# A change to a kernel

A Trainium2 kernel in raw Bass. Each change is traced through the code before it is run; then its result is given, and at the end why.

## The inputs

From the reference program:

~~~python
D_MODEL = 1024
BATCH = 1
SEQ = 256
DEPTH = 1
PLE_DIM = 256
D_FF = 2816
FFN_RES_WEIGHT = 0.5
NORM_EPS = 1e-6
Q_BLOCK = 128
MLA_HEADS = 8
MLA_NOPE = 64
MLA_ROPE = 32
MLA_QK = MLA_NOPE + MLA_ROPE
MLA_V = 64
Q_LORA = 384
KV_LORA = 256
ROPE_BASE = 10000.0
SB_HEADS = 8
SB_HEAD_DIM = 64
SB_WIDTH = SB_HEADS * SB_HEAD_DIM
MLA_WIDTH = MLA_HEADS * MLA_V
COL_CQ = Q_LORA
COL_CKV = KV_LORA
COL_KROPE = MLA_ROPE
COL_SB = 3 * SB_WIDTH
COL_GATES = 2 * D_MODEL
IN_COLS = COL_CQ + COL_CKV + COL_KROPE + COL_SB + COL_GATES
SPLITS = list(np.cumsum([COL_CQ, COL_CKV, COL_KROPE, COL_SB])[:])
DEPTH_2 = 2
N_A_LAYERS = DEPTH_2 // 2
N_B_LAYERS = DEPTH_2 - N_A_LAYERS
N_HEADS = 16
HEAD_DIM = 64
N_KV_GROUPS = 4
HEADS_PER_GROUP = N_HEADS // N_KV_GROUPS
D_FF_2 = 4 * D_MODEL
CONV_WIDTH = 3
CMP_BLOCK = 32
CMP_STRIDE = 16
SEL_BLOCK = 64
SEL_TOP_N = 16
WINDOW = 512
PHI_HIDDEN = 256
N_BUCKETS = 32
MAX_DISTANCE = 128
EPS = 1e-6
NEG_INF = -1e30
FORCED_SCORE = 1e9
def setup_inputs(seed=0):
    out = dict(first_inputs(seed))
    for name, value in second_inputs(seed + 1).items():
        if name != "x":
            out[name + "_2"] = value
    return out
def setup_inputs(seed=0):
    import zlib
    import numpy as np
    out = dict(_drawn_inputs(seed))
    spreads = {}
    factors = {'ffn1_norm': 5.319,
     'mix_norm': 4.787,
     'q_latent_norm': 8.0,
     'kv_latent_norm': 8.0,
     'q_head_norm': 8.0,
     'k_head_norm': 8.0,
     'ffn2_norm': 16.116,
     'ple_norm': 200.0,
     'kv_norm_2': 10.466,
     'cmp_pe_k_2': 200.0,
     'cmp_pe_v_2': 155.781,
     'rel_bias_2': 9.742,
     'norm_mix_2': 3.404,
     'norm_mlp_2': 8.0,
     'p': 5.334,
     'w_ple_gate': 7.445,
     'w_ple_proj': 5.198}
    for name, (base, spread) in spreads.items():
        noise = np.random.default_rng([zlib.crc32(name.encode()), seed]).standard_normal(out[name].shape)
        drawn = base * np.exp(spread * noise) if base else spread * noise
        out[name] = __import__('jax').numpy.asarray(drawn.astype(out[name].dtype))
    for name, factor in factors.items():
        out[name] = (out[name] * factor).astype(out[name].dtype)
    return out
~~~

## The kernel

This version passes the check below. Parts that the changes do not touch are left out, as marked.

~~~python
from contextlib import ExitStack
import numpy as np
import concourse.bass as bass
from concourse import mybir
F32 = mybir.dt.float32
F32R = mybir.dt.float32r
BF16 = mybir.dt.bfloat16
I32 = mybir.dt.int32
ALU = mybir.AluOpType
ACT = mybir.ActivationFunctionType
AX = mybir.AxisListType
P = 128
S = 256
D = 1024
KT = D // P
# ... lines 16 to 21 left out
HEADS, NOPE, ROPE = 8, 64, 32
# ... lines 23 to 31 left out
_sizes = [("ffn1", FF + FF // 2), ("latent", 3), ("sb_q", 2), ("sb_k", 2), ("sb_v", 2), ("q_up", 2),
          ("kv_up", 1), ("gates", 8), ("branch", 4), ("w_out", 4), ("ffn2", FF + FF // 2),
# ... lines 34 to 36 left out
C, _at = {}, 0
for _name, _n in _sizes:
    C[_name] = _at
# ... lines 40 to 62 left out
_const = [("ident", 128), ("tri", 128), ("sb_neg", 384), ("mla_neg", 256), ("bucket", 384),
          ("pick", 63), ("pick_two", 63), ("of_keys", 128), ("inv_freq", 1), ("turn", 1), ("shift", 1),
          ("sign", 1), ("has_any", 1)]
CN, _at = {}, 0
for _name, _n in _const:
    CN[_name] = _at
    _at += _n
N_CONST = _at
# ... lines 71 to 91 left out
DRAIN = {"latent": 0, "sb": 3, "gates": 7, "conv": 15}
# ... lines 93 to 96 left out
        self.eng, self.sem, self.n = eng, sem, 0
# ... lines 98 to 102 left out
    def done(self, ins):
        self.inc(ins)
        self.wait()
def program(nc, x_t, p_t, positions, weights, small, consts, rel_bias, bias_rows, bias_skew, out):
    with ExitStack() as ctx:
        def sb(name, shape, dt=F32):
            return ctx.enter_context(nc.sbuf_tensor(name, shape, dt))
        def sem(name):
            return ctx.enter_context(nc.semaphore(name))
        bank = ctx.enter_context(nc.psum_tensor("bank", [P, 8, 512], F32))
        raw = sb("raw", [P, RING, CH])
        w_hl = sb("w_hl", [P, RING, 2, CH], F32R)
        w_hi, w_lo = w_hl[:, :, 0, :], w_hl[:, :, 1, :]
        h = sb("h", [P, KT, S])
        x_at = nc.sbuf_base
        x_hl = sb("x_hl", [P, KT, 2, S], F32R)
        nsa_t = nc.alloc_sbuf_tensor_at("nsa_t", [P, 2, 2, 768], F32, offset=x_at)
        nsa_p = nc.alloc_sbuf_tensor_at("nsa_p", [P, 2, S], F32, offset=x_at + 2 * 2 * 768 * 4)
        out_g = nc.alloc_sbuf_tensor_at("out_g", [P, KT, S], F32, offset=x_at)
        over = nc.sbuf_base
        gate_or_bias = sb("gate_or_bias", [P, 16, S])
        heads = sb("heads", [P, 16, S])
        f_at = nc.sbuf_base
        x_f, y_f = sb("x_f", [P, KT, S]), sb("y_f", [P, KT, S])
        blk_k = nc.alloc_sbuf_tensor_at("blk_k", [P, 16, 2, 64], F32R, offset=f_at)
        sb_odd = [nc.alloc_sbuf_tensor_at(f"sb_odd{i}", [P, 2, S], F32, offset=nc.sbuf_base + (5 + 2 * i) * 2 * S * 4)
                  for i in range(2)]
        y_hl = sb("y_hl", [P, KT, 2, S], F32R)
        hidden = nc.alloc_sbuf_tensor_at("hidden", [P, 2 * MF, 2, S], F32R, offset=over)
        second = sb("second", [P, 2, 2, S])
        x_h, x_l = x_hl[:, :, 0, :], x_hl[:, :, 1, :]
# ... lines 134 to 141 stand in the diff
        t_m = sb("t_m", [P, S])
        sv = sb("sv", [P, 2, 512])
        mv = sb("mv", [P, 2, 512])
        par = sb("par", [P, N_SMALL])
        con = sb("con", [P, N_CONST])
        ones = sb("ones", [P, P])
        zeros = sb("zeros", [P, 512], BF16)
        relb = sb("relb", [33, 16])
        bias_1d = sb("bias_1d", [16, 384])
        pos_i, rope_tab = sb("pos_i", [P, S], I32), sb("rope_tab", [P, 2, S])
        v_pad = sb("v_pad", [P, 2, S + 2])
        stat = sb("stat", [P, 96])
        raw_landed = [sem(f"raw_landed{i}") for i in range(RING)]
        hi_split, lo_split, chunk_used = sem("hi_split"), sem("lo_split"), sem("chunk_used")
        first_hi, first_lo = sem("first_hi"), sem("first_lo")
        half_hi = sem("half_hi")
        x_in, first_in = [sem(f"x_in{j}") for j in range(2)], sem("first_in")
        gain_in, small_in, con_in, relb_in, pos_in, p_in = (
            sem("gain_in"), sem("small_in"), sem("con_in"), sem("relb_in"), sem("pos_in"), sem("p_in"))
        setup = sem("setup")
        sq_ready, ss_ready, ms_ready, r0_ready = sem("sq_ready"), sem("ss_ready"), sem("ms_ready"), sem("r0_ready")
        op_hi, op_lo = sem("op_hi"), sem("op_lo")
        second_out, sig_in = sem("second_out"), sem("sig_in")
        ffn_sig, hid_full, hid_hi, hid_lo = sem("ffn_sig"), sem("hid_full"), sem("hid_hi"), sem("hid_lo")
        acc_ready, h_upd, drained = sem("acc_ready"), sem("h_upd"), sem("drained")
        dve_step, act_step = sem("dve_step"), sem("act_step")
        ab_ready, sum_ready, r_ready, rt_mm, conv_full = (
            sem("ab_ready"), sem("sum_ready"), sem("r_ready"), sem("rt_mm"), sem("conv_full"))
        rope_ang, rope_sin = sem("rope_ang"), sem("rope_sin")
        sv_done, qk_raw, ss_head = sem("sv_done"), sem("qk_raw"), sem("ss_head")
        rq_mm, rq_done = sem("rq_mm"), sem("rq_done")
        r_head, bc_ready, normed, k_raw, kr_ready, kr_done = (
            sem("r_head"), sem("bc_ready"), sem("normed"), sem("k_raw"), sem("kr_ready"), sem("kr_done"))
        m_scores, m_max, m_exp, m_prob, m_pt, m_ptc, m_pv = (
            sem("m_scores"), sem("m_max"), sem("m_exp"), sem("m_prob"), sem("m_pt"), sem("m_ptc"), sem("m_pv"))
        s_z, s_abs, s_min, s_ln, s_l, s_e, s_x, s_a, s_pv = (
# ... lines 178 to 183 stand in the diff
        bias_mm = sem("bias_mm")
        gates_done, ple_raw, g_raw = sem("gates_done"), sem("ple_raw"), sem("g_raw")
        kv_done, blk_ready = sem("kv_done"), sem("blk_ready")
        phi_t = sem("phi_t")
        phi_sig, phi_hid, phi_mm, cmp_done = sem("phi_sig"), sem("phi_hid"), sem("phi_mm"), sem("cmp_done")
        q_done, g_sig = sem("q_done"), sem("g_sig")
        n_rec, n_fac, n_own_done, n_far_done = sem("n_rec"), sem("n_fac"), sem("n_own_done"), sem("n_far_done")
        n_last = sem("n_last")
        phi_low, phi_full, g_low = sem("phi_low"), sem("phi_full"), sem("g_low")
        n_near, n_ptx, g_tr, v_done = sem("n_near"), sem("n_ptx"), sem("g_tr"), sem("v_done")
        c_scores, c_sub, c_exp, c_prob, c_pt, c_ptc = (
            sem("c_scores"), sem("c_sub"), sem("c_exp"), sem("c_prob"), sem("c_pt"), sem("c_ptc"))
        n_scores, n_max, n_exp, n_pt, n_ptc, n_ptd, n_pv = (
            sem("n_scores"), sem("n_max"), sem("n_exp"), sem("n_pt"), sem("n_ptc"), sem("n_ptd"),
            sem("n_pv"))
        y_ready, stored, gained = sem("y_ready"), sem("stored"), sem("gained")
        def col(name, i=0, n=1):
            return par[:, SM[name] + i:SM[name] + i + n]
        def cst(name, n, i=0):
            return con[:, CN[name] + i:CN[name] + i + n]
        ident = cst("ident", P)
        flat = lambda t: t[:, :, :].rearrange("p a b -> p (a b)")
        x_flat, sq_flat, y_flat = flat(x_f), flat(sq), flat(y_f)
        x_hlf = x_hl[:, :, :, :].rearrange("p a b c -> p (a b c)")
        x_hf, x_lf = x_hlf[:, 0:KT * S], x_hlf[:, KT * S:2 * KT * S]
        by_l = lambda ap: ap.rearrange("p (l n) -> p l n", l=16)
        phi_second, phi_sum = second[0:60, 0, :, :], second[0:60, 1, :, :]
        two = lambda ap: ap.rearrange("p (a b) -> p a b", a=2)
        r_two = r_sb[:, :].rearrange("p (a b) -> p a b", a=1).to_broadcast([P, 2, S])
        m_p = [x_flat[:, 384 * i:384 * i + 384] for i in range(2)]
# ... lines 214 to 219 stand in the diff
        k_cmp = mv[:, 1, 0:64].rearrange("p (j e n) -> p j e n", j=2, e=2)
        nsa_g = mv[:, 1, 64:160].rearrange("p (a b) -> p a b", a=2)
        cmp_hid = sv[:, 0, 0:240].rearrange("p (w k n) -> p w k n", w=2, k=2)
        phi_h = sv[0:60, 1, :].rearrange("p (w n) -> p w n", w=2)
        second_flat = second[:, :, :, :].rearrange("p a b c -> p (a b c)")
        n_far = [x_flat[:, 0:1024], x_flat[:, 1024:2048], second_flat]
        n_own = [flat(t_ab), flat(hid_f), flat(nsa_p)]
        n_stat = [stat[:, 32 * i:32 * i + 32].rearrange("p (m q e b) -> p m q e b", m=4, q=2, e=2)
                  for i in range(3)]
        c_p = y_flat[:, 0:1024].rearrange("p (q t g n) -> p q t g n", q=2, t=4, g=4)
        c_t = y_flat[:, 1024:2048]
        c_n = (NVALID0, NCMP)
        k_rs, kr_cos, kr_sin = t_ab[:, 0, :], hid_f[64:128, 0, :], hid_f[64:128, 1, :]
        q_mult, lat_sq = second[:, 0, 0, :], second[:, 0, 1, :]
        rope_keys, rope_query = rope_tab[:, 0, :], rope_tab[:, 1, :]
        z_bank = (1, 3)
        sb_q, sb_k = y_f[:, 0:4, :], y_f[:, 4:8, :]
        gate = gate_or_bias
        lat_raw = heads[:, 0:5, :]
        n_q, n_ks, n_kw, n_vs, n_vw = heads[:, 0:8, :], heads[:, 8:10, :], heads[:, 10:12, :], heads[:, 12:14, :], heads[:, 14:16, :]
        def gate_parts(s):
# ... lines 241 to 246 left out
        def n_scaled(eng, t, q):
            ap, n = (n_own[t % 3], 128) if q == 0 else (n_far[t % 3], 256)
            ap = ap.rearrange("p (e b n) -> p e b n", e=2, b=2)
            fac = n_stat[t % 3][:, 3, q, :, :].rearrange("p e (b n) -> p e b n", n=1).to_broadcast([P, 2, 2, n])
            return eng.tensor_tensor(ap, ap, fac, ALU.mult)
        key_bank = (4, 5, 2, 3)
        gate_ends = {1: 1, 2: 2, 3: 3, 5: 4, 6: 5, 7: 6}
# ... lines 254 to 257 left out
        def _(sp):
# ... lines 259 to 266 left out
            sp.dma_start(con[:, :], consts).then_inc(con_in, 16)
# ... lines 268 to 278 left out
        def _(pool):
            for n, (t, value) in enumerate(((ones[:, :], 1.0), (zeros[:, :], 0.0), (v_pad[:, :, :], 0.0),
                                            (relb[32:33, :], NEG), (rope_query[0:64, :], 1.0))):
                if n >= 1:
                    pool.wait_ge(setup, n)
                nc.gpsimd.memset(t, value).then_inc(setup, 1)
            pool.wait_ge(setup, 5)
            def low(stage):
                b = HID[stage]
                for j in range(UPS[stage]):
# ... lines 289 to 293 left out
                    nc.gpsimd.tensor_tensor(hidden[:, at, 1, :], src, hidden[:, at, 0, :].bitcast(F32),
                                            ALU.subtract).then_inc(hid_lo, 1)
# ... lines 296 to 303 left out
            pool.dma_start(bass.AP(tensor=bias_skew, offset=0, ap=[[P * SKEW, G_HEADS], [SKEW, P], [1, LINE]]),
                           bass.AP(tensor=bias_rows, offset=0, ap=[[LINE, G_HEADS], [0, P], [1, LINE]])
                           ).then_inc(bias_out, 16)
            pool.wait_ge(bias_out, 32)
            pool.wait_ge(m_pv, 2 * HEADS)
# ... lines 309 to 313 left out
            toeplitz = bass.AP(tensor=bias_skew, offset=P - 1, ap=[[LINE, P], [P * SKEW, G_HEADS], [1, S]])
# ... lines 315 to 317 left out
            nc.gpsimd.memset(blk_k[:, :, :, 60:64].bitcast(F32), 0.0).then_inc(setup, 1)
            nc.gpsimd.memset(blk_v[:, :, :, 60:64].bitcast(F32), 0.0).then_inc(setup, 1)
            pool.wait_ge(op_lo, PC["blk_v"] + 1)
            nc.gpsimd.memset(v_cmp, 0.0).then_inc(setup, 1)
            nc.gpsimd.memset(y_flat[:, 0:1024], 0.0).then_inc(setup, 1)
# ... lines 323 to 328 left out
        def _(act):
            st = Steps(act, act_step)
            def split(c, s, turn):
# ... lines 332 to 335 left out
                nc.scalar.activation(dst, src, ACT.Copy).then_inc(hi_split, 1)
            def nxt(c):
                if c + RING < N_CHUNKS:
                    act.wait_ge(chunk_used, c + 1)
                    split(c + RING, c % RING, (c + RING) // RING + 1)
# ... lines 341 to 347 left out
            def hi(dst, src, full_sem=None, full_value=None, free=None):
# ... lines 349 to 352 left out
                nc.scalar.activation(dst, src, ACT.Copy).then_inc(op_hi, 1)
            def gained_hi(dst, src, name, a, b):
                for t in range(a, b):
                    ins = nc.scalar.activation(dst[:, t - a, :], src[:, t - a, :], ACT.Copy, scale=col(name, t))
# ... lines 357 to 380 left out
            def second_half(stage, n, dst, src):
                nc.scalar.activation(dst, src, ACT.Copy).then_inc(second_out, 1)
            def ups(stage):
                c0, b, e0 = C[stage], HID[stage], 0 if stage == "ffn1" else FF
                for j in range(UPS[stage]):
# ... lines 386 to 392 left out
                    if stage in ("ffn1", "ffn2"):
# ... lines 394 to 398 left out
                        nc.scalar.activation(hidden[:, j, 0, :], hid_f[:, 0, :], ACT.Copy).then_inc(hid_hi, 1)
                    else:
                        act.wait_ge(hid_full, b + j + 1)
                        nc.scalar.activation(hidden[:, 2 * j:2 * j + 2, 0, :], hid_f[:, :, :],
                                             ACT.Copy).then_inc(hid_hi, 1)
# ... lines 404 to 431 left out
            def gained_out(o):
                nc.scalar.activation(out_g[:, o, :], h[:, o, :], ACT.Copy, scale=col("final", o)).then_inc(gained, 1)
            nc.scalar.preload_act_table_set("natural_log_exp_and_others")
            for half in range(2):
# ... lines 436 to 444 left out
                for q in range(2 * half, 2 * half + 2):
                    a = slice(512 * q, 512 * q + 512)
                    nc.scalar.activation(w_hi[:, 0, a], raw[:, 0, a], ACT.Copy).then_inc(first_hi if q < 3 else hi_split, 1)
            act.wait_ge(raw_landed[1], 16)
            for q in range(2):
                a = slice(1024 * q, 1024 * q + 1024)
                nc.scalar.activation(w_hi[:, 1, a], raw[:, 1, a], ACT.Copy).then_inc(first_hi if q < 1 else hi_split, 1)
# ... lines 452 to 475 left out
            rsqrt("c_q")
            rsqrt("c_kv", load=False)
            nxt(C["sb_v"])
            act.wait_ge(rope_ang, 1)
            nc.scalar.activation(rope_keys, rope_keys, ACT.Sin).then_inc(rope_sin, 1)
            nc.scalar.preload_act_table_set("natural_log_exp_and_others")
            nxt(C["sb_v"] + 1)
            for j in range(2):
                act.wait_ge(chunk_used, C["q_up"] + j + 1)
                for t in range(2):
                    hd = 4 * j + 2 * t
                    nc.scalar.activation(sq[:, hd:hd + 2, :], two(bank[:, 2 - 2 * j + t, :]),
                                         ACT.Square).then_inc(sq_ready, 1)
                nxt(C["q_up"] + j)
            act.wait_ge(k_raw, 1)
            for t in range(2):
                nc.scalar.activation(x_f[:, 2 * t:2 * t + 2, :], two(bank[:, 4 + t, :]), ACT.Square).then_inc(sq_ready, 1)
            act.wait_ge(kr_ready, 1)
            nc.scalar.activation(heads[64:128, 8:16, :],
                                 kr_cos.rearrange("p (a b) -> p a b", a=1).to_broadcast([64, 8, S]),
                                 ACT.Copy).then_inc(kr_done, 1)
# ... lines 497 to 502 stand in the diff
                    c = slice(0, 128) if q == 0 else slice(128, 384)
                    o = 4 * (hd % 2) + q
                    nc.scalar.activation(m_p[hd % 2][:, c], m_p[hd % 2][:, c], ACT.Exp, scale=q_scale[:, q, hd:hd + 1],
                                         bias=stat[:, 8 + o:9 + o], accum_out=stat[:, 16 + o:17 + o]).then_inc(m_exp, 1)
            for hd in range(HEADS + 1):
                if hd < HEADS:
                    act.wait_ge(s_z, hd + 1)
                    if hd >= 1:
                        act.wait_ge(s_l, hd)
                    nc.scalar.activation(s_t1, bank[:, z_bank[hd % 2], 0:384], ACT.Abs).then_inc(s_abs, 1)
                    act.wait_ge(s_abs, hd + 1)
                    st.done(nc.scalar.activation(s_t1, s_t1, ACT.Exp, scale=-1.0))
                    nc.scalar.activation(s_t2, s_t1, ACT.Ln, bias=1.0).then_inc(s_ln, 1)
                    m_front(hd)
                if hd >= 1:
                    act.wait_ge(s_x, hd)
                    nc.scalar.activation(s_p[(hd - 1) % 2], s_p[(hd - 1) % 2], ACT.Exp).then_inc(s_a, 1)
                    act.wait_ge(m_pt, hd)
# ... lines 521 to 526 stand in the diff
                    t = hd // 2 - 1
                    act.wait_ge(m_pv, 2 * hd)
                    hi(y_h[:, t:8:4, :], two(bank[:, 4 + t % 2, :]), s_pv, hd)
            nxt(C["gates"] + 7)
            act.wait_ge(drained, DRAIN["gates"] + 8)
            for j in range(4):
                nc.scalar.activation(gate[:, 4 * j:4 * j + 4, :], gate[:, 4 * j:4 * j + 4, :],
                                     ACT.Sigmoid).then_inc(gates_done, 1)
            for half in range(2):
                nxt(C["branch"] + 2 * half)
                for j in range(2 * half, 2 * half + 2):
                    hi(x_h[:, 2 * j:2 * j + 2, :], x_f[:, 2 * j:2 * j + 2, :], merged_done, j + 1)
                nxt(C["branch"] + 2 * half + 1)
            w = C["w_out"]
            norm("ffn2", y_h, C["branch"] + 4, (w, w + 1, w + 2), w + 3)
            hi(x_h[:, 0:2, :], heads[:, 0:2, :], p_in, 16)
            ups("ffn2")
            downs("ffn2", "ple", y_h)
            for j in range(4):
                act.wait_ge(ple_raw, j + 1)
                g = y_f[:, 2 * j:2 * j + 2, :]
                nc.scalar.activation(g, g, ACT.Sigmoid).then_inc(ple_sig, 1)
# ... lines 549 to 560 left out
            def conv_turn(i):
# ... lines 562 to 565 left out
                nc.scalar.activation(y_h[:, bass.ds(i * 2, 2), :], y_f[:, bass.ds(i * 2, 2), :], ACT.Copy).then_inc(op_hi, 1)
# ... lines 567 to 584 left out
            nc.scalar.activation(second[0:48, 0, 0, :], bank[64:112, 2, 0:S], ACT.Copy).then_inc(g_low, 1)
# ... lines 586 to 592 left out
            def phi_gate(w):
                act.wait_ge(chunk_used, PHI[2 * w + 1] + 1)
                nc.scalar.activation(phi_second[:, w, :], bank[64:124, PHI_BANK[w], 0:256], ACT.Copy).then_inc(phi_low, 1)
# ... lines 596 to 605 left out
            for half in range(2):
                a = slice(1024 * half, 1024 * half + 1024)
                nc.scalar.activation(w_hi[:, c % RING, a], raw[:, c % RING, a], ACT.Copy).then_inc(
# ... lines 609 to 622 left out
            def n_copies(t):
# ... lines 624 to 626 left out
                nc.scalar.activation(nsa_t[:, t % 2, 0, 0:512], bank[:, 5, :], ACT.Copy).then_inc(n_ptc, 1)
                if t % 2 == 0:
                    act.wait_ge(n_pt, 2 * t + 2)
                    nc.scalar.activation(nsa_t[:, t % 2, :, 512:768], two(bank[:, 7, :]), ACT.Copy).then_inc(n_ptx, 1)
            def v_in(w):
                act.wait_ge(chunk_used, C["v_att"] + w + 1)
                for t in range(2):
                    nc.scalar.activation((n_vs, n_vw)[w][:, t, :], bank[:, 6 + w, t * 256:t * 256 + 256], ACT.Copy,
# ... lines 635 to 647 left out
            for t in range(2, PAIRS + 2):
# ... lines 649 to 655 left out
                if t == 2:
                    act.wait_ge(c_pt, 1)
                    nc.scalar.activation(c_t[:, 512:1024], bank[:, 1, :], ACT.Copy).then_inc(c_ptc, 1)
# ... lines 659 to 667 left out
        def _(dve):
            st = Steps(dve, dve_step)
            V = nc.vector
            def split(s, count):
                dve.wait_ge(hi_split, count)
                V.tensor_tensor(w_lo[:, s, :], raw[:, s, :], w_hi[:, s, :].bitcast(F32), ALU.subtract).then_inc(lo_split, 1)
            def nxt(c):
                if c + RING == C["nsa_gate"]:
                    g_hi, g_lo, g_raw_ = gate_parts(c % RING)
                    dve.wait_ge(hi_split, c + RING + 1)
                    V.tensor_tensor(g_lo, g_raw_, g_hi.bitcast(F32), ALU.subtract).then_inc(lo_split, 1)
                elif c + RING < N_CHUNKS:
                    split(c % RING, c + RING + 1)
# ... lines 681 to 686 left out
            def lo(dst, src, hi_part):
                made[0] += 1
                dve.wait_ge(op_hi, made[0])
                V.tensor_tensor(dst, src, hi_part.bitcast(F32), ALU.subtract).then_inc(op_lo, 1)
# ... lines 691 to 707 left out
            def gained_lo(dst, src, hi_part, name, a, b):
                made[0] += 1
                dve.wait_ge(op_hi, made[0])
                for t in range(a, b):
                    ins = V.scalar_tensor_tensor(out=dst[:, t - a, :], in0=src[:, t - a, :], scalar=col(name, t),
                                                 in1=hi_part[:, t - a, :].bitcast(F32), op0=ALU.mult,
                                                 op1=ALU.subtract)
# ... lines 715 to 805 left out
            def angles():
# ... lines 807 to 816 left out
                st.done(V.tensor_scalar(a, a, cst("inv_freq", 1), None, ALU.mult))
                st.done(V.tensor_scalar(n, a, float(1.0 / two_pi), cst("turn", 1), ALU.mult, ALU.add))
                st.done(V.tensor_scalar(n, n, 12582912.0, None, ALU.add))
                st.done(V.tensor_scalar(n, n, 12582912.0, None, ALU.subtract))
# ... lines 821 to 823 left out
                st.done(V.tensor_scalar(tab, tab, cst("shift", 1), None, ALU.add))
                V.tensor_scalar(tab, tab, pi, -pi, ALU.min, ALU.max).then_inc(rope_ang, 1)
            def rope_tables():
                dve.wait_ge(rope_sin, 1)
                st.done(V.tensor_scalar(rope_keys, rope_keys, cst("sign", 1), None, ALU.mult))
                dve.wait_ge(setup, 5)
# ... lines 830 to 845 left out
            for half in range(2):
# ... lines 847 to 849 left out
                for q in range(2 * half, 2 * half + 2):
# ... lines 851 to 855 left out
                    V.tensor_tensor(w_lo[:, 0, a], raw[:, 0, a], w_hi[:, 0, a].bitcast(F32),
                                    ALU.subtract).then_inc(first_lo if q < 3 else lo_split, 1)
            for q in range(2):
# ... lines 859 to 863 left out
                V.tensor_tensor(w_lo[:, 1, a], raw[:, 1, a], w_hi[:, 1, a].bitcast(F32),
                                ALU.subtract).then_inc(first_lo if q < 1 else lo_split, 1)
# ... lines 866 to 922 left out
            for j in range(2):
                dve.wait_ge(chunk_used, C["q_up"] + j + 1)
                for t in range(2):
                    hd = 4 * j + 2 * t
                    dve.wait_ge(sq_ready, SQ["head"] + 2 * j + t + 2)
                    V.tensor_tensor(heads[:, hd:hd + 2, :], two(bank[:, 2 - 2 * j + t, :]),
                                    q_mult.rearrange("p (a b) -> p a b", a=1).to_broadcast([P, 2, S]),
# ... lines 930 to 935 left out
            def keys_in(t):
                b = two(bank[:, 4 + t, :])
                dve.wait_ge(sq_ready, SQ["head"] + t + 6)
                for e in range(2):
                    k = heads[0:NOPE, 8 + 4 * t + e:8 + 4 * t + e + 3:2, :]
                    rows = slice(64 * e, 64 * e + 64)
                    lat = r_lat[rows, 1:2, :].to_broadcast([64, 2, S])
# ... lines 943 to 948 left out
            keys_in(0)
            newton("head", t_b[:, :], r_head)
            keys_in(1)
            dve.wait_ge(rq_mm, 1)
            r_q = bank[:, 0, 0:S].rearrange("p (t g i) -> p t i g", t=2, g=4)[:, :, 0:4, 0:2]
            for dst, factor_of_q in ((q_scale, float(QK) ** -0.5), (q_minus, -float(QK) ** -0.5)):
                V.tensor_scalar(dst.rearrange("p t (i g) -> p t i g", g=2), r_q, factor_of_q, None,
                                ALU.mult).then_inc(rq_done, 1)
            dve.wait_ge(kr_done, 1)
            for p in range(2):
                normed_keys(p)
            dve.wait_ge(chunk_used, C["kv_up"] + 1)
            for t in range(2):
                V.tensor_scalar(mv[:, t, :], bank[:, 2 + t, :], r_tok[:, 1, t:t + 1], None, ALU.mult).then_inc(qk_raw, 1)
            for p in range(2, 4):
                normed_keys(p)
            def gate_raw(j):
                dve.wait_ge(chunk_used, C["gates"] + j + 1)
                V.tensor_tensor(gate[:, 2 * j:2 * j + 2, :], two(bank[:, 6 + j % 2, :]), r_two,
                                ALU.mult).then_inc(drained, 1)
            def gates_in(j):
# ... lines 970 to 975 stand in the diff
                    dve.wait_ge(s_z, hd + 1)
                    dve.wait_ge(s_abs, hd + 1)
                    V.tensor_scalar(s_m, bank[:, z_bank[hd % 2], 0:384], -1.0, 0.0, ALU.mult, ALU.min).then_inc(s_min, 1)
                    dve.wait_ge(m_scores, hd + 1)
                    mp = m_p[hd % 2]
                    if hd >= 2:
                        dve.wait_ge(m_pt, hd - 1)
                    for q in range(2):
                        c = slice(0, 128) if q == 0 else slice(128, 384)
                        neg = cst("mla_neg", 128, 128) if q == 0 else cst("mla_neg", 256)
                        st.inc(V.tensor_tensor_reduce(mp[:, c], bank[:, 0, c], neg, 1.0, -3e38, ALU.add, ALU.max,
                                                      stat[:, o + q:o + q + 1]))
                    st.wait()
                    V.tensor_tensor(stat[:, 8 + o:10 + o], stat[:, o:o + 2], q_minus[:, :, hd],
                                    ALU.mult).then_inc(m_max, 1)
                if hd >= 1:
                    dve.wait_ge(s_e, hd)
                    if hd >= 3:
                        dve.wait_ge(s_pv, hd - 2)
                    V.tensor_tensor(s_p[(hd - 1) % 2], bank[:, z_bank[(hd - 1) % 2], 0:384], cst("sb_neg", 384), ALU.add).then_inc(s_x, 1)
                if hd < HEADS:
                    dve.wait_ge(s_ln, hd + 1)
                    dve.wait_ge(s_min, hd + 1)
                    if hd >= 1:
# ... lines 1000 to 1021 stand in the diff
            gates_in(7)
            dve.wait_ge(gates_done, 4)
            mla = (hid_f, sq[:, 2:4, :])
            for half in range(2):
                c = C["branch"] + 2 * half
                if half == 1:
                    dve.wait_ge(merged_done, 2)
                dve.wait_ge(chunk_used, c + 1)
                for t in range(2):
                    j = 2 * half + t
                    st.inc(V.tensor_tensor(mla[t][:, :, :], two(bank[:, 4 * half + t, :]), gate[:, 2 * j:2 * j + 2, :],
                                           ALU.mult))
                nxt(c)
                dve.wait_ge(chunk_used, c + 2)
                for t in range(2):
                    j = 2 * half + t
                    sbr = sq[:, 4 * t:4 * t + 2, :]
                    st.done(V.tensor_tensor(sbr, two(bank[:, 4 * half + 2 + t, :]), gate[:, 8 + 2 * j:10 + 2 * j, :],
                                            ALU.mult))
                    V.tensor_tensor(x_f[:, 2 * j:2 * j + 2, :], mla[t][:, :, :], sbr, ALU.add).then_inc(merged_done, 1)
                for j in range(2 * half, 2 * half + 2):
# ... lines 1043 to 1075 left out
            def conv_turn(i):
                st.n = i * 8 + n
                for j in range(2):
                    dve.wait_ge(chunk_used, i * 3 + (c0 + j + 1))
                    st.done(V.tensor_tensor(t_ab[:, j, :], bank[:, TURN + j, 0:S], t_m[:, :], ALU.mult))
                    V.tensor_tensor(v_pad[:, j, 2:S + 2], t_ab[:, j, :], bank[:, TURN + j, S:2 * S],
                                    ALU.mult).then_inc(drained, 1)
                    dve.wait_ge(drained, i * 3 + (DRAIN["conv"] + j + 1))
                    for k in range(3):
                        tap = 2 - k
                        w = par[:, bass.ds(i * 2 + (SM["conv_w"] + 8 * tap + j), 1)]
                        src = v_pad[:, j, tap:tap + S]
# ... lines 1088 to 1100 left out
                V.tensor_tensor(y_l[:, bass.ds(i * 2, 2), :], y_f[:, bass.ds(i * 2, 2), :],
                                y_h[:, bass.ds(i * 2, 2), :].bitcast(F32), ALU.subtract).then_inc(op_lo, 1)
# ... lines 1103 to 1119 left out
            def blocks(w, halves):
                dve.wait_ge(kv_done, w + 1)
                pe = col("pe_k" if w == 0 else "pe_v", 0, 16)
                for half in halves:
                    for e in range(2):
# ... lines 1125 to 1127 left out
                        V.tensor_tensor(dst[:, :, e:4:2, :], src[:, :, :, half:half + NCMP],
                                        pe[rows, :].rearrange("p (l a n) -> p l a n", a=1, n=1).to_broadcast(
# ... lines 1130 to 1166 left out
            st.done(V.tensor_scalar(g0, g0, cst("has_any", 1), None, ALU.mult))
# ... lines 1168 to 1179 left out
            for half in range(2):
# ... lines 1181 to 1185 left out
                ins = V.tensor_tensor(w_lo[:, c % RING, a], raw[:, c % RING, a], w_hi[:, c % RING, a].bitcast(F32),
                                      ALU.subtract)
# ... lines 1188 to 1233 left out
            dve.wait_ge(setup, 8)
# ... lines 1235 to 1244 left out
            dve.wait_ge(setup, 9)
            for q in range(2):
# ... lines 1247 to 1252 left out
                mx = c_max[:, q, :].rearrange("p (t g n) -> p t g n", t=4, n=1).to_broadcast([P, 4, 4, c_n[q]])
                V.tensor_tensor(c, c, mx, ALU.subtract).then_inc(c_sub, 1)
# ... lines 1255 to 1261 left out
            for q in range(2):
# ... lines 1263 to 1265 left out
                fac = c_fac[:, q, :].rearrange("p (t g n) -> p t g n", t=4, n=1).to_broadcast([P, 4, 4, c_n[q]])
# ... lines 1267 to 1302 left out
        def _(pe):
            mm = nc.tensor.matmul
            def product(out_, s, c, m, x, start, stop, **kw):
                mm(out_, w_hi[:, s, c:c + m], x[:, 0, :], start=start, stop=False, **kw)
                mm(out_, w_hi[:, s, c:c + m], x[:, 1, :], start=False, stop=False, **kw)
                return mm(out_, w_lo[:, s, c:c + m], x[:, 0, :], start=False, stop=stop, **kw)
            def wide(out_, s, c, m, x, start, stop):
                kw = dict(skip_group_check=True)
                mm(out_, w_hi[:, s, c:c + m], x, start=start, stop=False, **kw)
                return mm(out_[:, 0:S], w_lo[:, s, c:c + m], x[:, 0, :], start=False, stop=stop, **kw)
# ... lines 1313 to 1378 left out
            def tokens(s, bk, width, kts, x, base, first, last_):
                for t in range(2):
                    for n, k in enumerate(kts):
# ... lines 1382 to 1386 left out
                        kw = dict(skip_group_check=True)
                        mm(o, a, wh, start=first and n == 0, stop=False, **kw)
                        mm(o, a, wl, start=False, stop=False, **kw)
                        ins = mm(o, b, wh, start=False, stop=last_ and n == len(kts) - 1, **kw)
                return ins
            def sum_squares(count, bk=SUMS, tile=0):
                pe.wait_ge(sum_ready, count)
                mm(bank[:, bk, 0:S], ones[:, :], sq[:, tile, :], start=True, stop=True).then_inc(ss_ready, 1)
# ... lines 1395 to 1440 left out
            pe.wait_ge(setup, 4)
# ... lines 1442 to 1448 left out
            mm(bank[0:16, 6, 0:384], relb[:, :], con[0:33, CN["bucket"]:CN["bucket"] + 384], start=True,
# ... lines 1450 to 1465 left out
            for j in range(2):
# ... lines 1467 to 1470 left out
                for hh in range(4):
                    o = bank[:, 2 - 2 * j + hh // 2, (hh % 2) * S:(hh % 2) * S + S]
                    for k in range(3):
                        last = product(o, s, k * 512 + hh * P, P, y_hl[:, k, :, :], k == 0, k == 2)
                last.then_inc(chunk_used, 1)
            arrived(C["kv_up"] + 1)
            s = C["kv_up"] % RING
            for t in range(4):
                for k in range(2):
                    last = product(bank[:, 4 + t // 2, (t % 2) * S:(t % 2) * S + S], s, k * D + t * P, P, y_hl[:, 3 + k, :, :], k == 0, k == 1)
            last.then_inc(k_raw, 1)
            kw = dict(skip_group_check=True)
            for hd in range(8):
# ... lines 1484 to 1486 left out
                mm(bank[rows, SUMS, 0:S], cst("pick", 32, 31 - hd // 2), sq[:, hd, :], start=hd < 2, stop=hd >= 6, **kw)
            pe.wait_ge(sq_ready, SQ["head"] + 7)
            for o in range(4):
                rows = slice(64 + 32 * (o % 2), 96 + 32 * (o % 2))
                mm(bank[rows, SUMS, 0:S], cst("pick_two", 32, 31 - 2 * (o // 2)), x_f[:, o, :], start=o < 2, stop=o >= 2, **kw)
            mm(bank[:, SUMS, S:2 * S], con[64:96, CN["of_keys"]:CN["of_keys"] + P], x_f[64:96, 4, :], start=True,
               stop=True, **kw).then_inc(ss_ready, 1)
            pe.wait_ge(qk_raw, 2)
            tokens(s, lambda t: bank[:, 2 + t, :], 512, (3, 4), y_hl, [512, D + 512], True,
                   True).then_inc(chunk_used, 1)
            def gate_steps(a, b):
                for n in range(a, b):
                    u, k = n // KT, n % KT
                    j, t = u // 2, u % 2
                    c = C["gates"] + j
                    if t == 0 and k == 0:
# ... lines 1503 to 1505 left out
                        if j >= 2:
                            pe.wait_ge(drained, DRAIN["gates"] + j - 1)
# ... lines 1508 to 1510 left out
            def key_factors(first):
                for e in range(2):
                    for p in (first, first + 1):
                        at = 64 + 32 * (p % 2)
                        one = CN["ident"] + at + 2 * (p // 2) + e
                        row = con[at:at + 32, one:one + 1].to_broadcast([32, P])
                        ins = mm(bank[:, key_bank[p], e * S:e * S + S], row, t_b[at:at + 32, :], start=True, stop=True, **kw)
# ... lines 1518 to 1528 left out
            for hd in range(HEADS + 1):
                if hd < HEADS:
                    if hd == 1:
                        pe.wait_ge(normed, 4)
                    if hd >= 2:
                        pe.wait_ge(s_x, hd - 1)
                    z = bank[:, z_bank[hd % 2], :]
                    k = sb_k[:, hd // 2, :]
                    q = sb_q[:, hd // 2, :] if hd % 2 == 0 else sb_odd[hd // 4][:, hd // 2 % 2, :]
                    mm(z[:, 0:256], k[:, 0:128], q, start=True, stop=False, **kw)
                    mm(z[:, 256:384], k[:, 128:256], q[:, 128:256], start=False, stop=False, **kw).then_inc(s_z, 1)
                    if hd >= 1:
                        pe.wait_ge(m_max, hd)
                    q, k = heads[:, hd, :], heads[:, 8 + hd, :]
                    mm(bank[:, 0, 0:128], q[:, 0:128], k[:, 0:128], start=True, stop=True)
                    mm(bank[:, 0, 128:384], q[:, 128:256], k, start=True, stop=True).then_inc(m_scores, 1)
                if hd == 0:
                    pe.wait_ge(qk_raw, 10)
                    key_factors(2)
                    gate_steps(16, 32)
                if hd >= 1:
                    g = hd - 1
# ... lines 1551 to 1558 stand in the diff
                    mp, b2 = m_p[g % 2], bank[:, 2, :]
                    for blk in range(3):
                        ins = nc.tensor.transpose(b2[:, blk * P:blk * P + P], mp[:, blk * P:blk * P + P], ident)
                    ins.then_inc(m_pt, 1)
                    gate_steps(gate_at[g], gate_at[g + 1])
                    cols = slice(g * 64, g * 64 + 64)
                    ob = 4 + g // 2 % 2
                    pe.wait_ge(m_ptc, g + 1)
                    if g >= 4 and g % 2 == 0:
                        pe.wait_ge(op_lo, PC["o"] + g // 2 - 1)
                    pe.wait_ge(s_a, g + 1)
                    om, mt = bank[r, ob, 0:S], m_t[g % 2]
                    os, sp_ = bank[64 - 64 * (g % 2):128 - 64 * (g % 2), ob, S:2 * S], s_p[g % 2]
                    mm(om, mv[:, 0, cols], mt[:, 0:256], start=True, stop=False, **kw)
                    mm(os, sv[:, 0, cols], sp_[:, 0:256], start=True, stop=False, **kw)
                    mm(om[:, 128:256], mv[:, 1, cols], mt[:, 256:384], start=False, stop=True, **kw).then_inc(m_pv, 2)
                    mm(os[:, 128:256], sv[:, 1, cols], sp_[:, 256:384], start=False, stop=True, **kw).then_inc(s_pv, 1)
            gate_steps(124, 128)
            for half in range(2):
                for w in range(2):
                    c = C["branch"] + 2 * half + w
                    arrived(c + 1)
                    pe.wait_ge(op_lo, PC["o"] + 4)
                    for o in range(4):
                        dst = bank[:, 4 * half + 2 * w + o // 2, (o % 2) * S:(o % 2) * S + S]
                        for k in range(4):
                            last = product(dst, c % RING, k * 512 + o * P, P, y_hl[:, 4 * w + k, :, :], k == 0, k == 3)
# ... lines 1586 to 1591 left out
            feed_forward("ffn2", y_hl, 5)
            pe.wait_ge(h_upd, UPD["ple"] - KT + 6)
            project("ple_gate0", [0], y_hl, "ple")
# ... lines 1595 to 1601 left out
            for j in range(1, 4):
# ... lines 1603 to 1605 left out
                pair(PLE_GATE[j] % RING, j, y_hl).then_inc(chunk_used, 1)
# ... lines 1607 to 1616 left out
            two_pairs(c, (0, 1), y_hl, "conv", 3)
            for j in range(2, 4):
                arrived(c + j + 1)
                pair((c + j) % RING, j, y_hl).then_inc(chunk_used, 1)
# ... lines 1621 to 1629 left out
            kw = dict(skip_group_check=True)
            def query(j):
                c = NSA_Q[j]
                arrived(c + 1)
                pair(c % RING, NSA_Q_BANK[j], y_hl, "mix1" if j == 0 else None).then_inc(chunk_used, 1)
            def n_score(t):
# ... lines 1636 to 1638 left out
                def piece(e, o, tok, keys):
                    r = slice(64 * e, 64 * e + 64)
                    return mm(o, n_q[r, t, tok], heads[r, keys[0], keys[1]], start=True, stop=True, **kw)
# ... lines 1642 to 1669 left out
            def n_out(t):
# ... lines 1671 to 1675 left out
                for part in range(5):
                    for e in range(2):
# ... lines 1678 to 1681 left out
                        if part == 0:
                            mm(o, n_vs[:, 0, cols], nt[:, 0:256], start=True, stop=False, **kw)
                        elif part == 1:
                            mm(o, n_vw[:, 0, cols], nt[:, 256:512], start=False, stop=False, **kw)
                        elif part == 2:
                            mm(o, v_cmp[:, cols], c_t[:, (t % 4) * S:(t % 4) * S + S], start=False, stop=False, **kw)
                        elif part == 3:
                            mm(o[:, 128:256], n_vs[:, 1, cols], nt[:, 512:640], start=False, stop=False, **kw)
                        else:
                            ins = mm(o[:, 128:256], n_vw[:, 1, cols], nt[:, 640:768], start=False, stop=True, **kw)
# ... lines 1692 to 1703 left out
            for t in range(2):
                ins = T(bank[:, 5, 48 * t:48 * t + 48], t_a[0:48, P * t:P * t + P],
                        con[0:48, CN["ident"]:CN["ident"] + 48])
# ... lines 1707 to 1719 left out
            pe.wait_ge(setup, 7)
# ... lines 1721 to 1725 left out
            for w in range(2):
                pe.wait_ge(phi_hid, w + 1)
                for k in range(2):
                    at = 120 * w + 60 * k
                    ins = T(bank[:, 0, at:at + 60], phi_h[:, w, P * k:P * k + P], con[0:60, CN["ident"]:CN["ident"] + 60])
# ... lines 1731 to 1734 left out
            for g in range(4):
                e = g % 2
                for k in range(2):
                    at = 256 + (g // 2) * 16
                    mm(bank[64 * e:64 * e + 64, 0, at:at + NCMP],
                       col("phi_k2", k * 64, 64), cmp_hid[:, 0, k, g * NCMP:(g + 1) * NCMP],
                       start=k == 0, stop=k == 1, **kw)
            for g in range(4):
                for k in range(2):
                    ins = mm(bank[32 * g:32 * g + NCMP, 0, 320:384], cmp_hid[:, 1, k, g * NCMP:(g + 1) * NCMP],
                             col("phi_v2", k * 64, 64), start=k == 0, stop=k == 1, **kw)
# ... lines 1746 to 1763 left out
            def out_piece(j, p):
# ... lines 1765 to 1768 left out
                for t in range(2):
                    for k in range(KT // n * p, KT // n * (p + 1)):
                        last = product(bank[:, NSA_OUT_BANKS[j], t * S:(t + 1) * S], c % RING, k * 256 + t * P, P,
                                       y_hl[:, k, :, :], k == 0 and t == 0, k == KT - 1, skip_group_check=True)
# ... lines 1773 to 1803 left out
            for j in range(2, 4):
                c = C["nsa_out"] + j
                arrived(c + 1)
                pair(c % RING, NSA_OUT_BANKS[j], y_hl).then_inc(chunk_used, 1)
            feed_forward("mlp1", x_hl, 10)
            pe.wait_ge(sum_ready, 11)
            mm(bank[:, SUMS, 0:S], ones[:, :], sq[:, 0, :], start=True, stop=False)
# ... lines 1811 to 1813 left out
            mm(bank[:, SUMS, 0:S], ones[:, :], sq[:, KT - 1, :], start=False, stop=True).then_inc(ss_ready, 1)
NSA_ORDER = [(2 * (t // 4) + e) * 4 + t % 4 for t in range(8) for e in range(2)]
def make_constants():
    c = np.zeros((P, N_CONST), np.float32)
    def put(name, a, row=0):
        c[row:row + a.shape[0], CN[name]:CN[name] + a.shape[1]] = a
    i, j = np.arange(P)[:, None], np.arange(P)[None, :]
    put("ident", np.eye(P, dtype=np.float32))
    put("tri", (i >= j).astype(np.float32))
# ... lines 1823 to 1848 left out
def pack_weights(w):
# ... lines 1850 to 1880 left out
    q = w["w_q_up"][0].reshape(384, HEADS, QK)
# ... lines 1882 to 1970 left out
~~~

## The check

Each version is built for the chip and then run in the instruction-level simulator with its race detector on. The run must end, and the outputs must be finite and agree with the reference within bounds. A version can fail by a data race, a semaphore race, a deadlock, NaN or inf, wrong values, a read of memory that it has not written, or a refusal by the build. The simulator fills memory that was never written with NaN and refuses most reads of bytes that still belong to an earlier tile.

## Change 1, to the kernel above

~~~diff
--- before.py
+++ after.py
@@ -134,8 +134,10 @@
         y_h, y_l = y_hl[:, :, 0, :], y_hl[:, :, 1, :]
         blk_v = nc.alloc_sbuf_tensor_at("blk_v", [P, 16, 2, 64], F32R, offset=nc.sbuf_base)
         sq = sb("sq", [P, KT, S])
+        lo_ones = nc.alloc_sbuf_tensor_at("lo_ones", [P, 512], F32R, offset=nc.sbuf_base)
         hid_f = sb("hid_f", [P, 2, S])
         t_exp, t_a, t_b, r_sb = sb("t_exp", [P, S]), sb("t_a", [P, S]), sb("t_b", [P, S]), sb("r_sb", [P, S])
+        hi_tri = nc.alloc_sbuf_tensor_at("hi_tri", [P, 512], F32R, offset=nc.sbuf_base)
         t_ab = sb("t_ab", [P, 2, S])
         r_lat = sb("r_lat", [P, 2, S])
         r_tok = sb("r_tok", [P, 2, 2])
@@ -178,6 +180,8 @@
             sem("s_z"), sem("s_abs"), sem("s_min"), sem("s_ln"), sem("s_l"), sem("s_e"), sem("s_x"), sem("s_a"),
             sem("s_pv"))
         merged_done = sem("merged_done")
+        s_whole, tri_in = sem("s_whole"), sem("tri_in")
+        s_high = sem("s_high")
         masks = sem("masks")
         ple_sig = sem("ple_sig")
         bias_ready, bias_out, bias_in = sem("bias_ready"), sem("bias_out"), sem("bias_in")
@@ -214,6 +218,9 @@
         m_t = [x_flat[:, 768 + 384 * i:1152 + 384 * i] for i in range(2)]
         s_t1 = x_flat[:, 1536:1920]
         s_t2, s_m, s_lm = (sq_flat[:, 384 * i:384 * i + 384] for i in range(3))
+        s_hi, tri_r = hi_tri[:, 0:384], hi_tri[:, 384:512]
+        s_lo, ones_r = lo_ones[:, 0:384], lo_ones[:, 384:512]
+        past = v_pad[:, 0, 2:2 + P]
         s_p = [sq_flat[:, 1152 + 384 * i:1536 + 384 * i] for i in range(2)]
         v_cmp = mv[:, 0, 0:256]
         c_stat = mv[:, 1, 160:288].rearrange("p (a q h) -> p a q h", a=4, q=2)
@@ -497,6 +504,9 @@
             rsqrt("head", load=False)
             nxt(C["kv_up"])
             nxt(C["gates"])
+            act.wait_ge(kr_done, 1)
+            nc.scalar.activation(tri_r, cst("tri", P), ACT.Copy).then_inc(tri_in, 1)
+            nc.scalar.activation(ones_r, ones[:, :], ACT.Copy).then_inc(tri_in, 1)
             def m_front(hd):
                 act.wait_ge(m_max, hd + 1)
                 for q in range(2):
@@ -521,6 +531,11 @@
                     if hd >= 3:
                         act.wait_ge(m_pv, 2 * (hd - 2))
                     nc.scalar.activation(m_t[(hd - 1) % 2], bank[:, 2, 0:384], ACT.Copy).then_inc(m_ptc, 1)
+                if hd < HEADS:
+                    act.wait_ge(s_whole, hd + 1)
+                    if hd >= 1:
+                        act.wait_ge(s_e, hd)
+                    nc.scalar.activation(s_hi, s_lm, ACT.Copy).then_inc(s_high, 1)
                 if hd in gate_ends:
                     nxt(C["gates"] + gate_ends[hd])
                 if hd >= 2 and hd % 2 == 0:
@@ -970,6 +985,9 @@
                 gate_raw(j)
                 nxt(C["gates"] + j)
             dve.wait_ge(rq_done, 2)
+            dve.wait_ge(setup, 5)
+            V.tensor_scalar(past, cst("tri", P), -1.0, 1.0, ALU.mult, ALU.add).then_inc(tri_in, 1)
+            dve.wait_ge(tri_in, 3)
             for hd in range(HEADS + 1):
                 o = 4 * (hd % 2)
                 if hd < HEADS:
@@ -1000,22 +1018,25 @@
                         dve.wait_ge(s_e, hd)
                     st.done(V.tensor_tensor(s_lm, s_m, s_t2, ALU.subtract))
                     lm = s_lm.rearrange("p (a b) -> p a b", a=3)[:, 0:3:2, :]
-                    one = con[:, CN["tri"]:CN["tri"] + P].rearrange("p (a b) -> p a b", a=1).to_broadcast([P, 2, P])
-                    st.done(V.tensor_tensor(s_m.rearrange("p (a b) -> p a b", a=3)[:, 0:3:2, :], lm, one, ALU.mult))
-                    V.tensor_tensor(lm, lm, s_m.rearrange("p (a b) -> p a b", a=3)[:, 0:3:2, :],
-                                    ALU.subtract).then_inc(s_l, 1)
+                    two_past = past.rearrange("p (a b) -> p a b", a=1).to_broadcast([P, 2, P])
+                    V.tensor_tensor(lm, lm, two_past, ALU.mult).then_inc(s_whole, 1)
                     dve.wait_ge(m_exp, 2 * hd + 2)
                     st.done(V.reciprocal(stat[:, 24 + o:26 + o], stat[:, 16 + o:18 + o]))
                     V.tensor_scalar(mp[:, 0:128], mp[:, 0:128], stat[:, 24 + o:25 + o], None, ALU.mult)
                     V.tensor_scalar(mp[:, 128:384], mp[:, 128:384], stat[:, 25 + o:26 + o], None,
                                     ALU.mult).then_inc(m_prob, 1)
+                if hd in gate_ends:
+                    gate_raw(gate_ends[hd])
+                if hd < HEADS:
+                    dve.wait_ge(s_high, hd + 1)
+                    V.tensor_tensor(s_lo, s_lm, s_hi.bitcast(F32), ALU.subtract).then_inc(s_l, 1)
                 if hd == 0:
                     nxt(C["kv_up"])
                     gate_raw(0)
                 if hd == 1:
                     nxt(C["gates"])
                 if hd in gate_ends:
-                    gates_in(gate_ends[hd])
+                    nxt(C["gates"] + gate_ends[hd])
                 if hd >= 2 and hd % 2 == 0:
                     t = hd // 2 - 1
                     lo(y_l[:, t:8:4, :], two(bank[:, 4 + t % 2, :]), y_h[:, t:8:4, :])
@@ -1551,8 +1572,10 @@
                     r = slice(64 * (g % 2), 64 * (g % 2) + 64)
                     pe.wait_ge(s_l, g + 1)
                     e = bank[:, z_bank[g % 2], :]
-                    mm(e[:, 0:384], cst("tri", P), s_lm, start=False, stop=False, **kw)
-                    mm(e[:, 128:256], ones[:, :], s_lm[:, 256:384], start=False, stop=True, **kw).then_inc(s_e, 1)
+                    mm(e[:, 0:384], tri_r, s_hi, start=False, stop=False, **kw)
+                    mm(e[:, 0:384], tri_r, s_lo, start=False, stop=False, **kw)
+                    mm(e[:, 128:256], ones_r, s_hi[:, 256:384], start=False, stop=False, **kw)
+                    mm(e[:, 128:256], ones_r, s_lo[:, 256:384], start=False, stop=True, **kw).then_inc(s_e, 1)
                     pe.wait_ge(m_prob, g + 1)
                     if g >= 1:
                         pe.wait_ge(m_ptc, g)
~~~

### Trace

1. The diff, in order.
   - Allocation: `lo_ones` is laid at the base where `hid_f` starts (512 x 4 = 2048 bytes, all of `hid_f`). `hi_tri` is laid at the base where `t_ab` starts (2048 bytes, all of `t_ab`).
   - Semaphores `s_whole`, `tri_in`, `s_high`.
   - Views: `s_hi`/`tri_r` are `hi_tri` columns 0:384 and 384:512. `s_lo`/`ones_r` are the same columns of `lo_ones`. `past` is `v_pad[:, 0, 2:130]`.
   - ACT: two constant copies after `kr_done`; in the loop a copy `s_lm` to `s_hi`.
   - DVE: builds `past`, waits `tri_in` 3; masks with one multiply; `gate_raw` moves ahead of `s_l`; a subtract makes `s_lo`; `nxt` stays late.
   - PE: two fp32 matmuls become four F32R ones into the z bank.

2. Is the mask the same function? The old code formed lm - lm*tri on blocks 0 and 2. `past` is tri*(-1)+1, and tri holds 0 or 1, so lm*`past` gives the same values. `0:3:2` over three blocks of 128 still leaves block 1 whole. The multiply works in place on identical addresses, after `st.done` on the `s_lm` subtract. Values agree.

3. Are the F32R operands legal and accurate? `tri_r` and `ones_r` are written through F32R tiles by ACT, `s_hi` likewise, and `s_lo` by DVE with `s_hi.bitcast(F32)` as input, the pattern `w_hi`/`w_lo` uses. Each matmul pairs F32R with F32R. Widths 384 and 128 fit one bank. Tri and ones are exact in reduced precision, so hi plus lo carries nearly the whole fp32 value. The sum lands on z with start=False; z's first matmul starts the bank. The bits for columns 0:384 are set by the two z matmuls, so all four add, as the Trainium skill's PSUM page states for a matmul without `first_mm`.

4. Who writes the constants before PE reads them? PE waits `s_l` g+1. DVE raises `s_l` only after `dve.wait_ge(tri_in, 3)`. There are three increments in total, two from ACT and one from DVE, so 3 needs all of them and no other set of increments can meet it. The wait also covers DVE's own read of `past`.
   ACT's source `con` has landed: ACT passed `rope_ang`, which DVE raised after reading `inv_freq`. `ones`: ACT passed `kr_ready`, from DVE; `rope_tables` holds a `setup` 5 wait, though its call site is left out. PE's sums of squares read `ones` long before as well.

5. Does `past` disturb `v_pad`? The Pool memset is third in the `setup` chain, and DVE waits for 5 before writing. Conv later writes `v_pad[:, j, 2:S+2]` in full before the taps read it, and the zero pad in columns 0:2 is outside 2:130. Nothing stale survives.

6. Do the constant copies land on live bytes? `tri_r` is `t_ab[:, 1, 128:256]`; `k_rs` is `t_ab[:, 0, :]`, disjoint. `ones_r` is `hid_f[:, 1, 128:256]`, overlapping `kr_sin`. `kr_sin` belongs to DVE's key rotation; what ACT copies on `kr_ready` is `kr_cos`, so the combination is expected to be over by then. The combining lines are left out, as are the bodies of `newton` and `normed_keys` and the place of `q_scale`; no printed line puts them in these columns.
   The `s_hi` columns cover `k_rs`, but `s_hi` is first written after `s_whole` 1, a DVE increment behind `normed_keys` in a strict FIFO engine.

7. Loop by hand, hd=0. PE raises `s_z` 1, `m_scores` 1. ACT does Abs, Exp, Ln, then `m_front` after `m_max` 1. DVE forms `s_lm`, raises `s_whole` 1, waits `m_exp` 2, raises `m_prob`. Key 0 is not in `gate_ends`. ACT passes `s_whole` 1 with no `s_e` wait, raises `s_high` 1. DVE raises `s_l` 1, then runs `nxt(C["kv_up"])` and `gate_raw(0)`. PE's `gate_steps(16, 32)` may need that `nxt`, and nothing on this path awaits those steps. No cycle.

8. hd=1. DVE waits `s_e` 1, which PE raises after `s_l` 1. `s_whole` 2 follows. `gate_raw(1)` wants chunk 1: 16 steps a chunk, so it ends at step 32, in PE's hd=0 trip. ACT waits `s_x` 1, `m_pt` 1, copies, then `s_whole` 2 and `s_e` 1. PE raises `m_pt` 1 before its next gate steps. `nxt(C["gates"])` now comes after `gate_raw(1)`, but chunk 1 does not need the chunk that this call splits.

9. Can the moved `gate_raw` deadlock? It now holds back `s_l` hd+1, so the chunk must finish by PE's trip hd, inside `gate_steps(gate_at[hd-1], gate_at[hd])`. `gate_at` is left out. Its ends are implied: 32 after hd=0, and 124 before `gate_steps(124, 128)`. Eight even shares of 11.5 give about 43, 55, 66, 78, 89, 101, 112, 124. Chunks 2 to 6 end at 48, 64, 80, 96, 112, reached at trips 2, 3, 5, 6, 7. That is exactly `{1: 1, 2: 2, 3: 3, 5: 4, 6: 5, 7: 6}`, including the gap at 4. So each chunk ends in the trip whose key names it, if the spacing is that one.
   PE's trip hd before those steps needs `s_l` hd, `m_prob` hd and `m_ptc` hd-1, all from trip hd-1. Starting chunk j also needs `drained` 7+j-1, that is `gate_raw(j-2)`: at trip 5 chunk 5 needs `gate_raw(3)`, done at DVE trip 3. Closed on that spacing.

10. Middle trip hd=5 and last hd=7. ACT at 5: `s_x` 5, `m_pt` 5, `m_pv` 6, then `s_whole` 6 and `s_e` 5; its `nxt` follows `s_high`, so `s_high` never awaits a gate chunk. DVE: `gate_raw(4)`, then `s_high` 6, `s_l` 6. At 7: `gate_raw(6)` with chunk 6 ended near step 112. At 8, both new guards `hd < HEADS` are false; DVE waits `s_e` 8 for `s_x`.

11. Reuse across trips. `s_hi` is rewritten after `act.wait_ge(s_e, hd)`, raised on the last of four matmuls, which complete in program order. `s_lo`: DVE waits the same `s_e` hd before forming `s_lm`. `s_lm` is rewritten after ACT's copy (DVE passed `s_high`) and after the `s_lo` subtract, since `s_e` follows `s_l`. `s_t2`: ACT waits `s_l` hd, later than DVE's read. `hid_f` is next written as `mla[0]`, after DVE passed `s_e` 8. ACT's Abs read of the z bank precedes PE's adds, through `s_abs`, DVE and `s_l`.

12. `gate_raw` reads bank 6+j%2 while PE may fill the other; the refill of the same bank waits `drained`, whose order 0, 1, 2... is unchanged. `nxt` order on DVE is still kv_up, gates, gates+1, so the split counts hold.

13. Weighing. No fault is found on printed lines. The riskiest new access is ACT's write of `s_hi` over bytes PE reads, closed by `act.wait_ge(s_e, hd)`. What remains is the unseen `gate_at` (a deadlock if it were later than inferred) and unseen temporaries in `t_ab` or `hid_f` (a race). The forecast is a pass.

Verdict before the run: it passes the check (chance of passing: 83 in 100).

### Result

The version passed the check. It also gave the right result on a Trainium2 chip.

## Why change 1 passed

A near version failed with a data race:

~~~text
RaceCondition: Single-core race (core 0)
WRITE(y_hl) without proper synchronization with prior op READ(sb_odd1_54) which is PE instruction #1904, but this WRITE is only synchronized with PE instructions through #1866.
Prior Instruction I-6589 :  PE Matmult wait:S[s_x]>=4 out=[dt.float32@bank_set+1536:[[4096, 128], [1, 256]]] in=[dt.float32@sb_odd1_54_set:[[512, 128], [1, 256]], dt.float32@y_f_set+1536:[[2048, 128], [1, 128]]] start_tensor_calc=True stop_tensor_calc=False tile_size=(128, 128) tile_position=(0, 0) 
[cut]
~~~

From that version to this one:

~~~diff
--- before.py
+++ after.py
@@ -135,6 +135,8 @@
         blk_v = nc.alloc_sbuf_tensor_at("blk_v", [P, 16, 2, 64], F32R, offset=nc.sbuf_base)
         sq = sb("sq", [P, KT, S])
+        lo_ones = nc.alloc_sbuf_tensor_at("lo_ones", [P, 512], F32R, offset=nc.sbuf_base)
         hid_f = sb("hid_f", [P, 2, S])
         t_exp, t_a, t_b, r_sb = sb("t_exp", [P, S]), sb("t_a", [P, S]), sb("t_b", [P, S]), sb("r_sb", [P, S])
+        hi_tri = nc.alloc_sbuf_tensor_at("hi_tri", [P, 512], F32R, offset=nc.sbuf_base)
         t_ab = sb("t_ab", [P, 2, S])
         r_lat = sb("r_lat", [P, 2, S])
@@ -217,7 +219,6 @@
         s_t1 = x_flat[:, 1536:1920]
         s_t2, s_m, s_lm = (sq_flat[:, 384 * i:384 * i + 384] for i in range(3))
-        spare = [y_hl[:, 3 + 4 * i, :, :].rearrange("p a b -> p (a b)") for i in range(2)]
-        s_hi, s_lo = (t[:, 0:384] for t in spare)
-        tri_r, ones_r = (t[:, 384:512] for t in spare)
+        s_hi, tri_r = hi_tri[:, 0:384], hi_tri[:, 384:512]
+        s_lo, ones_r = lo_ones[:, 0:384], lo_ones[:, 384:512]
         past = v_pad[:, 0, 2:2 + P]
         s_p = [sq_flat[:, 1152 + 384 * i:1536 + 384 * i] for i in range(2)]
@@ -504,5 +505,5 @@
             nxt(C["kv_up"])
             nxt(C["gates"])
-            act.wait_ge(chunk_used, C["kv_up"] + 1)
+            act.wait_ge(kr_done, 1)
             nc.scalar.activation(tri_r, cst("tri", P), ACT.Copy).then_inc(tri_in, 1)
             nc.scalar.activation(ones_r, ones[:, :], ACT.Copy).then_inc(tri_in, 1)
~~~

The easiest place to break is where the split operands live, since `s_lo` is rewritten every head. Here `lo_ones` takes its offset just before `hid_f` and `hi_tri` just before `t_ab`: 512 F32R columns, 2048 bytes, exactly one host each. The `kr_cos` copy from `hid_f` ends before DVE passes `kr_done`. Later rewrites follow `s_e`, raised on the last of four matmuls, which complete in program order (skill page).

The near version put `s_lo` and `ones_r` in `y_hl[:, 7]`. `sb_odd` is allocated at the same base, at `(5 + 2 * i) * 2 * S * 4`. One `y_hl` tile is 2048 bytes, so `sb_odd1` is tile 7 exactly. The message's reader waits `s_x` 4, writes bank 3 (1536 = 3 x 512) and reads `y_f` tile 6: the z matmul of head 5. The writer is not named; likely it is DVE's `s_lo` of head 4. That write is behind `s_z` 5, whereas head 5's matmul raises `s_z` 6, and `s_x` 4 comes before the write in DVE's trip. Nothing orders the pair.

The deciding rule comes from code and message: where two names lie over the same bytes, a write under one must be ordered after the last reader under the other that still needs them. On a chip the near version could feed head 5 overwritten queries (not run).

The trace in hindsight. The forecast was right. Step 11 traced each rewrite of `s_hi`, `s_lo` and `s_lm` to `s_e` or `s_high`.

One phrase in step 10 is false: "so `s_high` never awaits a gate chunk". ACT runs in order, and the `nxt(C["gates"] + gate_ends[hd])` of an earlier trip waits `chunk_used`, so trip 5's `s_high` stands behind trip 3's wait on gates chunk 3. At trip 5 the same trip's chunk is excluded. Step 9's "So each chunk ends in the trip whose key names it" is also false for key 1: chunk 1 ends at step 32 in PE's trip 0, as step 8 says, one trip before its key, which does no harm.

Step 6 rested on left-out lines (key rotation, `newton`), step 9 on a guessed spacing of `gate_at`. The pass settles, for the simulator, that neither gave a race or a deadlock; the right result on the chip was reported separately.

To carry over. When new operands are laid over an existing buffer, work out the byte range of every other name allocated at an offset in that buffer, and check the last reader under each such name against each repeated write, not only the first.
